# A change to a kernel

A Trainium2 kernel in Tile. Each change is traced through the code before it is run; then its result is given, and at the end why.

## The inputs

From the reference program:

~~~python
D_MODEL = 1024
BATCH = 1
SEQ = 512
DEPTH = 2
DEC_BATCH = 8
DEC_SEQ = 8
PAST_LEN = 2048
PAGE_SIZE = 128
RET_HEADS = 8
RET_DK = 64
RET_DV = 128
RET_CHUNK = 128
SWA_HEADS = 8
SWA_KV_HEADS = 2
SWA_GROUP = SWA_HEADS // SWA_KV_HEADS
SWA_HD = 64
WINDOW = 128
MEM_HEADS = 4
MEM_HD = 128
N_MEM = 256
D_FF = 4 * D_MODEL
ROPE_THETA = 10000.0
LN_EPS = 1e-5
GN_EPS = 1e-5
ALPHA = (2 * DEPTH) ** 0.25
BETA = (8 * DEPTH) ** -0.25
RET_QK_W = RET_HEADS * RET_DK
RET_V_W = RET_HEADS * RET_DV
SWA_Q_W = SWA_HEADS * SWA_HD
SWA_KV_W = SWA_KV_HEADS * SWA_HD
MEM_W = MEM_HEADS * MEM_HD
IN_WIDTHS = (RET_QK_W, RET_QK_W, RET_V_W, RET_V_W, SWA_Q_W, SWA_KV_W, SWA_KV_W, MEM_W, D_MODEL, D_MODEL, D_MODEL)
IN_IS_VALUE = (False, False, True, False, False, False, True, False, False, False, False)
IN_W = sum(IN_WIDTHS)
IN_OFFSETS = [int(o) for o in np.cumsum(IN_WIDTHS)[:-1]]
kernel_name = 'hybrid_retention_sinkswa_memxattn_step'
F32 = jnp.float32
~~~

The reference program's inputs, by name, type and shape:

~~~text
x_prompt: float32 [1, 512, 1024]
x_sample: float32 [8, 8, 1024]
state_ret: float32 [2, 8, 8, 64, 128]
cache_swa_k: float32 [2, 8, 128, 2, 64]
cache_swa_v: float32 [2, 8, 128, 2, 64]
cache_mem_k: float32 [2, 8, 256, 4, 128]
cache_mem_v: float32 [2, 8, 256, 4, 128]
mem_prompt: float32 [1, 256, 1024]
w_in: float32 [2, 1024, 7424]
w_br_ret: float32 [2, 1024, 1024]
w_br_swa: float32 [2, 512, 1024]
w_br_mem: float32 [2, 512, 1024]
w_out: float32 [2, 1024, 1024]
w_mem_kv: float32 [2, 1024, 1024]
attn_sinks: float32 [2, 8]
ret_gn_g: float32 [2, 8, 128]
ln1_g: float32 [2, 1024]
ln1_b: float32 [2, 1024]
w_up: float32 [2, 1024, 4096]
w_down: float32 [2, 4096, 1024]
ln2_g: float32 [2, 1024]
ln2_b: float32 [2, 1024]
~~~

## The kernel

This version passes the check below. Parts that the changes do not touch are left out, as marked.

~~~python
import numpy as np
import concourse.bass as bass
import concourse.bacc as bacc
import concourse.tile as tile
from concourse import mybir
from concourse.bass_utils import run_bass_kernel_spmd
F32 = mybir.dt.float32
F32R = mybir.dt.float32r
I32 = mybir.dt.int32
AF = mybir.ActivationFunctionType
ALU = mybir.AluOpType
AX = mybir.AxisListType
PSUM = bass.MemoryType.PSUM
DRAM = bass.MemoryType.DRAM
P = 128
D = 1024
SEQ = 512
DEPTH = 2
NB = 8
NT = 8
PAST = 2048
EPS = 1e-5
ALPHA = (2 * DEPTH) ** 0.25
NG = {"A": 288, "B": 288}
OFF = {"A": 0, "B": 288}
POFF = {"A": 32, "B": 0}
# ... lines 27 to 32 stand in the diff
EARLY = 0.4
EARLY_PE = -0.8
LEAD = 4.0
DN_SKEW = 7
START = 3
STEP = 2
CAP_M = 4
# ... lines 40 to 45 stand in the diff
    ("rq", "rk", "rv", "rg", "sq", "sk", "sv", "mq", "gr", "gs", "gm"),
    (0, 512, 1024, 2048, 3072, 3584, 3712, 3840, 4352, 5376, 6400)))
def head_perm():
    n = np.arange(64)
    q, r = n // 32, n % 32
    return np.where(r < 16, q * 16 + r, 32 + q * 16 + (r - 16))
def gammas():
    return 1.0 - np.exp2(-5.0 - np.arange(8, dtype=np.float64))
def unit_order():
    o = [("mk", m) for m in range(4)] + [("mv", i) for i in range(4)]
    for p in range(4):
        o += [("rk", p), ("rq", p), ("rv", p, 0), ("rv", p, 1), ("rg", 2 * p), ("rg", 2 * p + 1)]
    o += [("sv", 0), ("sk", 0)] + [("sq", m) for m in range(4)]
    for m in range(8):
        o += [("gr", m), ("br", m)]
    o += [("mq", m) for m in range(4)]
    for g, b in (("gs", "bs"), ("gm", "bm")):
# ... lines 63 to 70 stand in the diff
    wall = np.empty((DEPTH * UNITS, P, 8, P), np.float32)
    perm = head_perm()
    swa_rows = np.concatenate([
        np.concatenate([np.arange(64) + i * 64, np.arange(64) + (4 + i) * 64]) for i in range(4)])
    def full(w, cols):
        return w[:, cols].reshape(8, P, P).transpose(1, 0, 2)
    def half(w, i):
        a = w[:, i * 256:(i + 1) * 256].reshape(4, P, 2, P)
        return a.transpose(1, 2, 0, 3).reshape(P, 8, P)
    for l in range(DEPTH):
        wb_swa = w_br_swa[l][swa_rows]
        for u, key in enumerate(order):
            k, m = key[0], key[1]
            if k in ("rq", "rk"):
                c = COLS[k] + np.concatenate([(2 * m) * 64 + perm, (2 * m + 1) * 64 + perm])
                v = full(w_in[l], c)
            elif k == "sq":
                c = COLS[k] + np.concatenate([m * 64 + perm, (4 + m) * 64 + perm])
                v = full(w_in[l], c)
            elif k == "sk":
                v = full(w_in[l], COLS[k] + np.concatenate([perm, 64 + perm]))
            elif k in ("sv", "rg", "mq", "gr", "gs", "gm"):
                v = full(w_in[l], COLS[k] + m * P + np.arange(P))
            elif k == "rv":
                c = COLS[k] + m * 256 + np.arange(256)
                i = key[2]
                a = w_in[l][i * 512:(i + 1) * 512][:, c].reshape(4, P, 256)
                v = a.transpose(1, 0, 2).reshape(P, 8, P)
            elif k == "mk":
                v = full(w_mem_kv[l], m * P + np.arange(P))
            elif k == "mv":
                a = w_mem_kv[l][m * 256:(m + 1) * 256, 512:].reshape(2, P, 512)
                v = a.transpose(1, 0, 2).reshape(P, 8, P)
            elif k == "br":
                v = full(w_br_ret[l], m * P + np.arange(P))
            elif k == "bs":
                v = half(wb_swa, m)
            elif k == "bm":
                v = half(w_br_mem[l], m)
# ... lines 110 to 118 stand in the diff
    perm = head_perm()
    g = gammas()
    half = 32
    inv = (10000.0 ** (-np.arange(half) / half)).astype(np.float32)
    pos = by_group(np.arange(SEQ), np.tile(PAST + np.arange(NT), NB)).astype(np.float32)
    ang = (pos[:, None] * inv[None, :]).astype(np.float32)
    cos = np.cos(ang.astype(np.float64)).astype(np.float32)
    sin = np.sin(ang.astype(np.float64)).astype(np.float32)
    n = np.arange(64)
    f = perm % 32
    first = (n % 32) < 16
    cosT = cos[:, f].T
    sinT = np.where(first[:, None], -sin[:, f].T, sin[:, f].T)
    rope = np.stack([np.tile(cosT, (2, 1)), np.tile(sinT, (2, 1))], 1).astype(np.float32)
    j = np.arange(P)[:, None]
    i = np.arange(P)[None, :]
    js = np.arange(64)[:, None]
    i_s = np.arange(64)[None, :]
    rc = np.zeros((4, P, 512), np.float32)
    for p in range(4):
        for e in range(2):
            gh = g[2 * p + e]
            rc[p, :, e * P:(e + 1) * P] = np.where(i >= j, 0.125 * gh ** np.maximum(i - j, 0), 0.0)
            rc[p, e * 64:(e + 1) * 64, 256:384] = gh ** (np.arange(P) + 1.0)
            same = (js // 8 == i_s // 8) & (i_s >= js)
            rc[p, :64, 384 + e * 64:448 + e * 64] = np.where(same, 0.125 * gh ** np.maximum(i_s - js, 0), 0.0)
# ... lines 145 to 153 left out
    vm[:] = ((np.arange(P) % 32) // 8)[:, None] == np.arange(4)[None, :]
# ... lines 155 to 160 left out
    kk = np.arange(256)[None, :]
    qq = np.arange(P)[:, None]
    c["wm"] = np.where((kk <= qq + P) & (kk > qq), 0.0, NEG)
    pr = np.arange(P)
    tq = (pr % 8)[:, None]
    bq = (pr // 32)[:, None]
    ck = np.arange(P)[None, :]
    nk = np.arange(32)[None, :]
    c["sm"] = np.concatenate([np.where(ck > tq, 0.0, NEG),
                              np.where((nk // 8 == bq) & (nk % 8 <= tq), 0.0, NEG)], 1)
    mm = (np.arange(32)[None, :] // 8) == np.arange(4)[:, None]
    c["mm"] = np.tile(mm.reshape(1, 128).astype(np.float64), (P, 1))
    off, parts, o = {}, [], 0
    for k, v in c.items():
        off[k] = (o, o + v.shape[1])
        o += v.shape[1]
        parts.append(v.astype(np.float32))
    return rope, rc, np.ascontiguousarray(np.concatenate(parts, 1)), off
# ... lines 179 to 214 stand in the diff
    return 8 if l == DEPTH - 1 else DN_SKEW
class Clock:
    HOP = 0.15
    def __init__(self):
        self.te = dict.fromkeys(("tensor", "vector", "scalar", "gpsimd", "sync", "dma"), 0.0)
        self.mem = {}
    @property
    def now(self):
        return self.te["tensor"]
    @staticmethod
    def span(ap):
        step, rows = ap.ap[0]
        lo, p0 = ap.offset % step, ap.offset // step
        return lo, lo + sum((n - 1) * abs(st) for st, n in ap.ap[1:]) + 1, p0, p0 + rows
    def last(self, ap, kinds, eng=None):
        lo, hi, p0, p1 = self.span(ap)
        t = 0.0
        for l, h, q0, q1, kind, end, e in self.mem.get(ap.tensor.name, ()):
# ... lines 233 to 236 left out
        lo, hi, p0, p1 = self.span(ap)
# ... lines 238 to 267 left out
    def op(self, eng, fn, out, ins, kw, store):
        te = self.te
        start = max([te[eng], self.last(out, "w" if store else "wr", eng)] + [self.last(i, "w", eng) for i in ins])
        if fn == "dma_start":
            te[eng] = start + {"gpsimd": 1.04, "scalar": 0.05, "sync": 0.05}[eng]
            go = max(te["dma"], start + (2.7 if eng == "gpsimd" else 1.1))
# ... lines 274 to 304 left out
class Filler:
# ... lines 306 to 308 left out
        self.gens = []
        self.tick = None
        self.late = []
    def add(self, gen, lane=0):
        self.gens.append([gen, self.clock.now, lane])
        self.gens.sort(key=lambda r: r[2])
    def later(self, fn, wait, *aps):
        self.late.append((self.t + wait, fn, aps))
    def flush(self, upto=None):
        due = [x for x in self.late if upto is None or x[0] <= upto or self.ok(x[2])]
        self.late = [x for x in self.late if x not in due]
        for _, f, _ in due:
# ... lines 321 to 325 left out
    def advance(self, dt):
        self.t += dt
        busy = set()
        for rec in list(self.gens):
            if rec[2] in busy:
                continue
            busy.add(rec[2])
            while rec in self.gens and rec[2] < 5 and self.ok(rec[1]):
                self.step(rec)
        self.flush(self.t)
        if self.tick is not None:
            self.tick()
        te = self.clock.te
        if self.gens and self.gens[0][2] == 5 and self.ok(self.gens[0][1]) \
                and max(te["scalar"], te["vector"]) < self.clock.now + 0.3:
            self.step(self.gens[0])
    def step(self, rec):
        try:
            v = next(rec[0])
# ... lines 345 to 350 stand in the diff
                self.step(rec)
    def drain(self):
        self.flush()
        while self.gens:
            busy = set()
            for rec in list(self.gens):
                if rec[2] in busy:
                    continue
                busy.add(rec[2])
                self.step(rec)
class Builder:
    def __init__(self, nc, tc, I, O, coff, pools):
        self.tc, self.I, self.O, self.coff = tc, I, O, coff
        self.clock = Clock()
        self.nc = Engines(nc, self.clock)
        self.sb, self.ps, self.dr = pools
        self.n = 0
        self.fill = Filler(self.clock)
# ... lines 369 to 377 stand in the diff
        self.n += 1
        if bufs is None:
            tag, bufs = "T", N_T
        return self.sb.tile(shape, dt, tag=tag, name=f"{tag}{self.n}", bufs=bufs)
    def dram(self, shape):
        self.n += 1
        return self.dr.tile(shape, F32, tag=f"d{self.n}", name=f"d{self.n}", bufs=1)
    def bank(self, tag):
        self.n += 1
        t = self.ps.tile([P, 512], F32, tag=tag, name=f"p{tag}{self.n}", bufs={"g": 3, "a": 5}[tag])
        if tag == "g":
            self.banks.append(t.tensor.name)
            if len(self.banks) > 3:
                te = self.clock.te
# ... lines 392 to 398 stand in the diff
        return self.tile([P, n], tag=tag, bufs=2)
    def warm(self):
        self.qz = self.tile([P, 2, 320], tag="qz", bufs=1)
        for e in range(2):
            self.nc.vector.memset(self.qz[:, e], 0.0)
        ps = self.bank("a")
        for _ in range(WARM):
            self.nc.tensor.matmul(ps[:, 0:128], lhsT=self.qz[:, 0, 0:128], rhs=self.qz[:, 0, 0:128], start=True,
# ... lines 407 to 409 left out
    def consts(self):
        self.ones = self.tile([P, P], F32R, tag="ones", bufs=1)
        t = self.u(P)
        self.nc.vector.memset(t, 1.0 / D)
        self.nc.scalar.copy(self.ones, t)
        w = self.I["cst"].shape[1]
        self.cst = self.tile([P, w], tag="cst", bufs=1)
        self.rope = self.tile([P, 2, TOK], tag="rope", bufs=1)
        self.par = self.tile([P, DEPTH, 52], tag="par", bufs=1)
    def c(self, name, rows=P):
        a, b = self.coff[name]
        return self.cst[:rows, a:b]
    def soonest(self, choices, *ins):
        c = self.clock
        t = max([c.now] + [c.ready((i,)) for i in ins])
        return getattr(self.nc, min(choices, key=lambda x: max(c.te[x[0]], t) + x[1])[0])
    def pick(self, *ins, bias=0.0):
        n = ins[0].free_size()
        return self.soonest((("vector", 0.068 + n / 960.0 + bias), ("gpsimd", 0.15 + n / 480.0)), *ins)
    def rounded(self, hi, src):
        n = src.free_size()
        e = self.soonest((("scalar", 0.094 + n / 1200.0), ("vector", 0.2 + n / 1920.0)), src)
        (e.copy if e is self.nc.scalar else e.tensor_copy)(hi, src)
    def split_into(self, hi, lo, src, flexible=False):
        if flexible:
            self.rounded(hi, src)
        else:
            self.nc.scalar.copy(hi, src)
        e = self.pick(hi) if flexible else self.nc.vector
        e.tensor_tensor(lo, src, hi.bitcast(F32), ALU.subtract)
    def fetch(self, u):
        self.raw[u] = self.tile([P, 8, P])
# ... lines 442 to 469 stand in the diff
        self.split_next += 1
    def run(self, steps, cap=3):
        self.cap = cap
        last = {}
        for i, (units, *_) in enumerate(steps):
            for u in units:
                last[u] = i
        for i, (units, fn, tick) in enumerate(steps):
            while units and self.split_next <= max(units):
                self.feed()
# ... lines 480 to 499 stand in the diff
        n = NG[g]
        def fn():
            ps = self.bank("g")[:, :n]
            self.gemm(ps, u, list(slots), lambda i: (X[g]["h"][i // 4][:, i % 4, :], X[g]["l"][i // 4][:, i % 4, :]))
            evac(g, ps)
# ... lines 505 to 510 stand in the diff
        r = {}
        for g in "AB":
            r[g] = {"h": [], "l": []}
            for k in "hl":
                for j in range(nt):
                    r[g][k].append(self.tile([P, 4, NG[g]], F32R))
        return r
    def load_x(self, X):
        sync = self.nc.sync
        raws = []
        def part(g, j):
            raw = self.tile([P, 4, NG[g]])
            sync.dma_start(raw, self.I["xT"][:, 4 * j:4 * j + 4, OFF[g]:OFF[g] + NG[g]])
            raws.append((g, raw))
        def const(*names):
            for k in names:
                sync.dma_start(getattr(self, k), self.I[k])
        todo = [lambda: part("A", 0), lambda: part("A", 1), lambda: const("cst"), lambda: part("B", 0),
                lambda: part("B", 1), lambda: const("rope", "par")]
        def split():
            for i in range(4):
                while i >= len(raws):
                    yield 0.5
                g, raw = raws[i]
                yield (raw,)
                X.setdefault(g, {"h": [], "l": []})
                h = self.tile([P, 4, NG[g]], F32R)
                lo = self.tile([P, 4, NG[g]], F32R)
                self.split_into(h, lo, raw, True)
                X[g]["h"].append(h)
                X[g]["l"].append(lo)
# ... lines 542 to 552 left out
    def start(self):
        M = self.M = {}
# ... lines 555 to 557 left out
        raw = [self.tile([P, 8, P]) for _ in range(START)]
# ... lines 559 to 568 left out
        for h, o, r, src in parts:
            self.nc.sync.dma_start(r, src)
        for h, o, r, src in parts:
# ... lines 572 to 576 left out
    def first(self, evac):
        M = self.M
        def fn():
            ps = [self.bank("g")[:, :256] for _ in range(START)]
            for k in range(0, 8, 2):
                for u in range(START):
                    for s in (k, k + 1):
                        (hi, lo), xh, xl = self.w[u], M["h"][s // 4][:, s % 4, :], M["l"][s // 4][:, s % 4, :]
                        self.nc.tensor.matmul(ps[u], lhsT=hi[:, s, :], rhs=xh, start=(s == 0), stop=False)
                        self.nc.tensor.matmul(ps[u], lhsT=lo[:, s, :], rhs=xh, start=False, stop=False)
                        self.nc.tensor.matmul(ps[u], lhsT=hi[:, s, :], rhs=xl, start=False, stop=(s == 7))
                    if k < 6:
                        self.fill.advance(6 * mm_us(256))
                    else:
                        evac(u, ps[u])
        return (list(range(START)), fn, 6 * mm_us(256))
    def rsqrt(self, out, v, n):
        V = self.nc.vector
# ... lines 595 to 598 left out
        for _ in range(3):
# ... lines 600 to 602 left out
    def norm_ev(self, g, y, l, gi, eps, out, scale=None, bias=1.0):
        nc = self.nc
        V, S, T, G = nc.vector, nc.scalar, nc.tensor, nc.gpsimd
        n = NG[g]
        st = {}
# ... lines 608 to 638 left out
        def last():
# ... lines 640 to 664 left out
            rb = r.unsqueeze(1).to_broadcast([P, 2, n])
# ... lines 666 to 689 left out
            step = 1 if out is None else STEP
            wait = ()
            for i in range(0, 4, step):
                yield wait + tuple(z[i:i + step])
# ... lines 694 to 713 left out
        def ev(m, ps):
            yt = y[m // 4][:, m % 4, :]
# ... lines 716 to 721 left out
            if m == 0:
                st["acc"] = self.tile([P, n], tag="acc" + g, bufs=1)
# ... lines 724 to 731 left out
            if m == 4:
                st["s2"] = self.tile([P, 512], tag={"A": "s", "B": "rc"}[g], bufs=1)[:, :n]
# ... lines 734 to 749 left out
        ev.st = st
# ... lines 751 to 755 left out
        V = self.nc.vector
# ... lines 757 to 761 left out
    def retention(self, l, p, qk, rv, rvs, sg, GR):
        nc = self.nc
        V, S, T = nc.vector, nc.scalar, nc.tensor
# ... lines 765 to 767 left out
        rc = self.tile([P, 512], tag="rc", bufs=1)
# ... lines 769 to 771 left out
        st = self.small(18, "rst")
# ... lines 773 to 861 left out
        ps = [self.bank("a"), self.bank("a")]
# ... lines 863 to 910 left out
        ps = [self.bank("a"), self.bank("a")]
# ... lines 912 to 921 left out
        for g_ in "AB":
            src = wt[:, :, OFF[g_]:OFF[g_] + NG[g_]]
# ... lines 924 to 929 left out
        V, S = nc.vector, nc.scalar
# ... lines 931 to 960 left out
    def swa_prompt(self, l, c, sq, sk, sv, SW):
        nc = self.nc
        V, S, T = nc.vector, nc.scalar, nc.tensor
# ... lines 964 to 970 left out
        sb = [self.tile([P, 4, w]) for _ in range(2)]
# ... lines 972 to 1022 left out
        ps = self.bank("a")
# ... lines 1024 to 1030 left out
    def swa_sample(self, l, sq, sk, svs, SW):
        nc = self.nc
        V, S, T = nc.vector, nc.scalar, nc.tensor
# ... lines 1034 to 1038 left out
        sb = self.tile([P, 4, 160])
# ... lines 1040 to 1062 left out
        ps = self.bank("a")
# ... lines 1064 to 1092 left out
    def mem_prompt(self, h, mq, mk, mv, ME):
        nc = self.nc
        V, S, T = nc.vector, nc.scalar, nc.tensor
# ... lines 1096 to 1100 left out
        for i, g in enumerate("AB"):
            src, hi = mq[g][:, h, POFF[g]:POFF[g] + 256], q[:, 0, i * 256:(i + 1) * 256]
# ... lines 1103 to 1141 left out
        ps = self.bank("a")
# ... lines 1143 to 1157 left out
    def mem_sample(self, kt, l, f, mq, ME):
        nc = self.nc
        V, S, T = nc.vector, nc.scalar, nc.tensor
        ident = self.c("ident")
        sc = 128.0 ** -0.5
        mm = self.c("mm").rearrange("p (b c) -> p b c", b=4)
# ... lines 1164 to 1169 left out
        ps = self.bank("a")
# ... lines 1171 to 1188 left out
        ps = self.bank("a")
# ... lines 1190 to 1192 left out
        for kb in range(2):
            yield (ps[:, kb * P:(kb + 1) * P],)
            for b in range(4):
                V.tensor_tensor(pz[:, kb, b].rearrange("p (h c) -> p h c", h=4),
                                ps[:, kb * P:(kb + 1) * P].rearrange("p (h c) -> p h c", h=4),
                                mm[:, b].unsqueeze(1).to_broadcast([P, 4, 32]), ALU.mult)
        po = self.bank("a")
        for b in range(4):
# ... lines 1201 to 1206 left out
            if b < 2:
                vt.append(self.mem_load("mcv", l, f * 4 + b + 2))
        o = self.u(P)
        yield (po,)
        V.tensor_scalar(o, po[:, 0:P], den, None, ALU.mult)
        yield Pe((o,))
        ps = self.bank("a")
        T.transpose(ps[:, 0:P], o, ident)
        yield (ps[:, 0:P],)
        yield from self.hi_lo(ME[g]["h"][0][:, :, cs], ME[g]["l"][0][:, :, cs],
                              ps[:, 0:P].rearrange("p (h c) -> p h c", h=4))
    def layer(self, l, X):
# ... lines 1219 to 1225 stand in the diff
        mkd = self.dram([P, 4, 256])
        mvd = self.dram([P, 2, 512])
        if l == 0:
            self.xs = self.dram([P, 8, TOK])
        steps = []
        def mk_ev(m, ps):
            S.copy(mk[:, m, :], ps)
        def mk_step(m):
            def fn():
                ps = self.bank("g")[:, :256]
                self.gemm(ps, uid["mk", m], list(range(8)),
                          lambda i: (M["h"][i // 4][:, i % 4, :], M["l"][i // 4][:, i % 4, :]))
                mk_ev(m, ps)
            return ([uid["mk", m]], fn, 6 * mm_us(256))
        if l == 0:
            steps.append(self.first(mk_ev))
        steps += [mk_step(m) for m in range(0 if l else START, 4)]
        mvps = {}
        def mv_step(i):
            def fn():
                if i == 0:
                    mvps[0], mvps[1] = self.bank("g"), self.bank("g")
                hi, lo = self.w[uid["mv", i]]
                hi = hi.rearrange("p (k a) c -> p k (a c)", k=2)
                lo = lo.rearrange("p (k a) c -> p k (a c)", k=2)
                for t in range(2):
                    for k in range(2):
                        kk = 2 * i + k
                        xh = M["h"][kk // 4][:, kk % 4, t * P:(t + 1) * P]
                        xl = M["l"][kk // 4][:, kk % 4, t * P:(t + 1) * P]
                        T.matmul(mvps[t], lhsT=xh, rhs=hi[:, k], start=(kk == 0), stop=False)
                        T.matmul(mvps[t], lhsT=xh, rhs=lo[:, k], start=False, stop=False)
                        T.matmul(mvps[t], lhsT=xl, rhs=hi[:, k], start=False, stop=(kk == 7))
                    if t == 0:
                        self.fill.advance(6 * mm_us(512))
                if i == 3:
                    for t in range(2):
                        S.copy(mv[:, t, :], mvps[t])
                    nc.gpsimd.dma_start(self.O["mv"][l], mv)
                    nc.gpsimd.dma_start(mvd, mv)
                    nc.gpsimd.dma_start(mkd, mk)
# ... lines 1267 to 1280 left out
        GR = {g: {"h": [], "l": []} for g in "AB"}
        xs = self.tile([P, 8, P], F32R)
# ... lines 1283 to 1288 left out
        for p in range(4):
            if p % 2 == 0:
                for g in "AB":
                    for k in "hl":
                        GR[g][k].append(self.tile([P, 4, NG[g]], F32R))
            qk = self.tile([P, 2, TOK])
            rv = self.tile([P, 4, 256])
# ... lines 1296 to 1298 left out
            def rope_ev(idx, qk=qk):
                def ev(g, ps):
                    self.rope_evac(ps, qk[:, idx, OFF[g]:OFF[g] + NG[g]], OFF[g], NG[g])
# ... lines 1302 to 1307 left out
            def rv_step(ts, p=p, rv=rv, rvs=rvs):
                us = [uid["rv", p, 0], uid["rv", p, 1]]
                def fn():
                    ps = self.bank("g")
                    for n, t in enumerate(ts):
                        g = "A" if t < 2 else "B"
                        a = POFF[g] + t % 2 * P
                        o = ps[:, n * 256:(n + 1) * 256]
                        for kk in range(8):
                            hi, lo = self.w[us[kk // 4]]
                            wh = hi.rearrange("p (k a) c -> p k (a c)", k=4)[:, kk % 4]
                            wl = lo.rearrange("p (k a) c -> p k (a c)", k=4)[:, kk % 4]
                            if t < 4:
                                xh = X[g]["h"][kk // 4][:, kk % 4, a:a + P]
                                xl = X[g]["l"][kk // 4][:, kk % 4, a:a + P]
                                T.matmul(o, lhsT=xh, rhs=wh, start=(kk == 0), stop=False)
                                T.matmul(o, lhsT=xh, rhs=wl, start=False, stop=False)
                                T.matmul(o, lhsT=xl, rhs=wh, start=False, stop=(kk == 7))
                            else:
                                T.matmul(o, lhsT=xs[:, kk], rhs=wh, start=(kk == 0), stop=False)
                                T.matmul(o, lhsT=xs[:, kk], rhs=wl, start=False, stop=(kk == 7))
                            if kk % 2:
                                self.fill.advance((6 if t < 4 else 4) * mm_us(256))
                    if ts[0] < 4:
                        S.copy(rv[:, ts[0]:ts[-1] + 1, :], ps.rearrange("p (t c) -> p t c", c=256))
                    else:
                        t = self.u(256)
                        S.copy(t[:64], ps[64:, :256])
                        V.tensor_tensor(rvs, ps[:64, :256], t[:64], ALU.add)
# ... lines 1337 to 1340 left out
            def rg_ev(e, sg=sg):
                def ev(g, ps):
                    t = self.tt()[:, :NG[g]]
                    S.activation(t, ps, AF.Tanh, scale=0.5)
                    V.scalar_tensor_tensor(sg[:, e, OFF[g]:OFF[g] + NG[g]], t, 1.0, ps, ALU.add, ALU.mult)
# ... lines 1346 to 1351 left out
        steps = []
# ... lines 1353 to 1357 left out
        def sv_ev(g, ps):
# ... lines 1359 to 1361 left out
            def gen():
# ... lines 1363 to 1375 left out
        def sk_ev(g, ps):
            o = OFF[g]
            self.rope_evac(ps, sk[:, o:o + NG[g]], o, NG[g])
            if g == "B":
                def gen():
# ... lines 1381 to 1400 left out
        self.fill.drain()
# ... lines 1402 to 1407 left out
        def gate_ev(m):
            def ev(g, ps):
                t = self.tt()[:, :NG[g]]
                S.activation(t, ps, AF.Tanh, scale=0.5)
                ts[m, g] = t
            return ev
        def br_ev(m):
            def ev(g, ps):
                V.scalar_tensor_tensor(mg[m // 4][g][:, m % 4, :], ts.pop((m, g)), 1.0, ps, ALU.add, ALU.mult)
            return ev
        steps = []
# ... lines 1419 to 1422 left out
        mk, mv = [], []
# ... lines 1424 to 1434 left out
        steps = []
# ... lines 1436 to 1440 left out
        self.fill.drain()
# ... lines 1442 to 1447 left out
        for gen in mem:
            self.fill.add(gen, 3)
        def add_ev(m, final=None):
            def ev(g, ps):
                w = self.u(NG[g])
                V.scalar_tensor_tensor(w, ts.pop((m, g)), 1.0, ps, ALU.add, ALU.mult)
                dst = mg[m // 4][g][:, m % 4, :]
                if final is None:
                    V.tensor_tensor(dst, dst, w, ALU.add)
                else:
                    V.tensor_tensor(w, dst, w, ALU.add)
                    h = final[g]["h"][m // 4][:, m % 4, :]
                    S.copy(h, w)
                    lo = final[g]["l"][m // 4][:, m % 4, :]
                    self.fill.later(lambda: V.tensor_tensor(lo, w, h.bitcast(F32), ALU.subtract), 1.5, h)
            return ev
        steps = []
# ... lines 1465 to 1473 left out
        def load_y():
            src = self.I["xT"] if l == 0 else self.xs
# ... lines 1476 to 1479 left out
        steps = []
        for i in range(4):
            if i == 3:
                steps.append(([], load_y, 0.0))
            for m in (2 * i, 2 * i + 1):
                steps += self.both(uid["gm", m], X, gate_ev(m))
            if i == 0:
                steps.append(([], lambda: [self.fill.finish(gen) for gen in mem], 0.0))
            for e in range(2):
                steps += self.both(uid["bm", i], ME, add_ev(2 * i + e, M2), range(4 * e, 4 * e + 4))
        self.run(steps)
        del ME
        def skewed(keys, src, ev, skew, order="AB"):
            n = len(keys) - skew
            r = []
            for m in range(n):
                r += self.both(uid[keys[m]], src, ev(m))
            for g in order:
                r += [self.mstep(uid[keys[m]], g, src, ev(m)) for m in range(n, len(keys))]
            return r
        S.preload_act_table_set("natural_log_exp_and_others")
        X1 = {g: {"h": [], "l": []} for g in "AB"}
        n1 = {g: self.norm_ev(g, y[g], l, 0, 4 * EPS, X1, 2 * ALPHA) for g in "AB"}
        def wo_ev(m):
            def ev(g, ps):
                if (m, g) == (7, "B"):
                    self.fill.finish(n1["A"].st["last"])
                n1[g](m, ps)
            return ev
# ... lines 1509 to 1556 stand in the diff
                self.fill.add(self.load_mem(self.M), 5)
            self.run(skewed(keys, H, lambda m: lambda g, ps: n2[g](m, ps), dn_skew(l), "AB" if X2 else "BA"),
                     7 if X2 else 8)
            self.before = {g: lambda g=g: n2[g].st["last"] for g in "AB"}
        return X2
    def lazy(self, step, gen):
        def fn():
            self.fill.finish(gen())
            step[1]()
        return (step[0], fn, step[2])
def kernel(**inputs):
    a = {k: np.asarray(v) for k, v in inputs.items()}
    perm = head_perm()
    inv_perm = np.argsort(perm)
    rope, rc, cst, coff = make_consts()
    x = by_group(a["x_prompt"][0], a["x_sample"].reshape(64, D))
    ar = {}
    ar["wall"] = pack_weights(*(a[k] for k in ("w_in", "w_br_ret", "w_br_swa", "w_br_mem", "w_out", "w_mem_kv",
                                               "w_up", "w_down")))
    ar["xT"] = x.reshape(TOK, 8, P).transpose(2, 1, 0)
    ar["memT"] = a["mem_prompt"][0].reshape(256, 8, P).transpose(2, 1, 0)
    ar["rope"], ar["rc"], ar["cst"] = rope, rc, cst
    par = np.zeros((P, DEPTH, 52), np.float32)
    for l in range(DEPTH):
        for i, k in enumerate(("ln1_g", "ln1_b", "ln2_g", "ln2_b")):
# ... lines 1582 to 1605 left out
    I = {k: nc.dram_tensor("in_" + k, v.shape, F32, kind="ExternalInput").ap() for k, v in ar.items()}
    O = {k: nc.dram_tensor("out_" + k, s, F32, kind="ExternalOutput").ap() for k, s in outs.items()}
    with tile.TileContext(nc) as tc:
        with tc.tile_pool(name="sb", bufs=1) as sb, tc.tile_pool(name="ps", bufs=1, space=PSUM) as ps, \
                tc.tile_pool(name="dr", bufs=1, space=bass.MemoryType.DRAM) as dr:
            with tc.manual_schedule():
                B = Builder(nc, tc, I, O, coff, (sb, ps, dr))
# ... lines 1613 to 1615 left out
                X = {}
# ... lines 1617 to 1620 left out
                for l in range(DEPTH):
                    X = B.layer(l, X)
                B.fill.drain()
# ... lines 1624 to 1631 left out
    mk = o["mk"].transpose(0, 2, 1, 3).reshape(DEPTH, 1, 256, 4, P)
    mv = o["mv"].transpose(0, 2, 1, 3).reshape(DEPTH, 1, 256, 4, P)
# ... lines 1634 to 1640 left out
~~~

## The check

Each version is built for the chip and then run in the instruction-level simulator with its race detector on. The run must end, and the outputs must be finite and agree with the reference within bounds. A version can fail by a data race, a semaphore race, a deadlock, NaN or inf, wrong values, a read of memory that it has not written, or a refusal by the build. The simulator fills memory that was never written with NaN and refuses most reads of bytes that still belong to an earlier tile. Tile gives a tile its slot at its first write; tiles of one tag take their slots in the order in which the code first writes them, while other ready work may be reordered; a deadlock over slots is found when the kernel is built.

## Change 1, to the kernel above

~~~diff
--- before.py
+++ after.py
@@ -27,6 +27,7 @@
 SOFF = {"A": 0, "B": 256}
 TOK = SEQ + NB * NT
 UNITS = 154
+ORDER_DH = (0, 2, 1, 3)
 SKEW_WO = 8
 SKEW_UP = 8
 LOOK = 24.0
@@ -40,6 +41,7 @@
 WARM = 8
 XFROM = 5
 N_T = 38
+BLOCKS = 7
 SHUF = [(i + 16) % 32 for i in range(32)]
 NEG = -1.0e30
 COLS = dict(zip(
@@ -63,8 +65,13 @@
         for i in range(4):
             o += [(g, 2 * i), (g, 2 * i + 1), (b, i)]
     o += [("wo", m) for m in range(8)]
-    for c in range(4):
-        o += [("up", c, m) for m in range(8)] + [("dn", c, m) for m in range(8)]
+    o += [("up", m) for m in range(8)] + [("dh", 0, j) for j in ORDER_DH]
+    for q in range(2, 8):
+        for j in range(2):
+            o += [("ua", q, j), ("ub", q, j)]
+            if q < 7:
+                o += [("dh", q - 1, k) for k in ORDER_DH[2 * j:2 * j + 2]]
+    o += [("dn", m) for m in range(8)]
     return o
 def pack_weights(w_in, w_br_ret, w_br_swa, w_br_mem, w_out, w_mem_kv, w_up, w_down):
     order = unit_order()
@@ -110,9 +117,18 @@
             elif k == "wo":
                 v = full(w_out[l], m * P + np.arange(P))
             elif k == "up":
-                v = full(w_up[l], (m * 8 + key[2]) * P + np.arange(P))
+                v = full(w_up[l], m * P + np.arange(P))
+            elif k in ("ua", "ub"):
+                f, g = (full(w_up[l], (m * 4 + 2 * key[2] + i) * P + np.arange(P)) for i in range(2))
+                if k == "ub":
+                    f, g = g, f
+                v = np.concatenate([f[:, :4], g[:, 4:]], 1)
+            elif k == "dh":
+                rows = w_down[l][m * 512:(m + 1) * 512]
+                v = np.concatenate([rows[:, (2 * key[2] + i) * P:(2 * key[2] + i + 1) * P].reshape(4, P, P).transpose(1, 0, 2)
+                                    for i in range(2)], 1)
             else:
-                v = full(w_down[l][m * 1024:(m + 1) * 1024], key[2] * P + np.arange(P))
+                v = full(w_down[l][3072:], m * P + np.arange(P))
             wall[l * UNITS + u] = v
     return wall
 def make_consts():
@@ -179,36 +195,36 @@
 def by_group(prompt, sample):
     return np.concatenate([sample[:32], prompt, sample[32:]], 0)
 def mm_us(n):
-    return n / 2400.0 + 0.0025
-def plan():
-    a, b, c = 24 * mm_us(NG["A"]), 24 * mm_us(NG["B"]), 24 * mm_us(256)
-    t, out = 0.0, []
-    order = unit_order()
+    return n / 2400.0 + 0.0134
+def items():
+    r = []
     for l in range(DEPTH):
-        i = 0
-        while i < UNITS:
-            k = order[i][0]
-            if k in ("mk", "mv"):
-                out.append(t)
-                t += c
-            elif l and order[i] == ("rk", 0):
-                out += [t, t + a]
-                t += 2 * (a + b)
-                i += 1
-            elif k == "rv":
-                out += [t, t]
-                t += 4.67 * c
-                i += 1
-            elif order[i] in (("wo", 8 - SKEW_WO), ("up", 0, 0), ("dn", 3, 8 - dn_skew(l))):
-                s = {"dn": dn_skew(l), "wo": SKEW_WO, "up": SKEW_UP}[k]
-                for j in range(s):
-                    out.append(t)
-                    t += a if k != "dn" or l < DEPTH - 1 else b
-                t += s * (b if k != "dn" or l < DEPTH - 1 else a)
-                i += s - 1
-            else:
-                out.append(t)
-                t += a + b
+        for i, k in enumerate(unit_order()):
+            u = l * UNITS + i
+            if k[0] == "ua":
+                r += [(u + 1, (l,) + k, b) for b in range(BLOCKS)]
+            elif k[0] != "ub":
+                r.append((u, (l,) + k, None))
+    return r
+def plan(todo):
+    n, c = 24 * mm_us(288), 24 * mm_us(256)
+    t, out, i = 0.0, [], 0
+    while i < len(todo):
+        l, k, m = todo[i][1][0], todo[i][1][1], todo[i][1][2]
+        skew = {("wo", 8 - SKEW_WO): SKEW_WO, ("up", 0): SKEW_UP, ("dn", 8 - dn_skew(l)): dn_skew(l)}.get((k, m), 0)
+        if l and (k, m) == ("rk", 0):
+            skew = 2
+        if skew:
+            out += [t + j * n for j in range(skew)]
+            t += 2 * skew * n
+            i += skew
+        elif k == "rv":
+            out += [t, t]
+            t += 4.67 * c
+            i += 2
+        else:
+            out.append(t)
+            t += {"mk": c, "mv": c, "ua": n / 2}.get(k, 2 * n)
             i += 1
     return out
 def dn_skew(l):
@@ -345,6 +361,10 @@
             rec[1] = self.clock.now + v if isinstance(v, float) else v
         except StopIteration:
             self.gens.remove(rec)
+    def idle(self, gen):
+        return all(rec[0] is not gen for rec in self.gens)
+    def push(self, gen):
+        self.step(next(rec for rec in self.gens if rec[0] is gen))
     def finish(self, gen):
         for rec in list(self.gens):
             while rec[0] is gen and rec in self.gens:
@@ -369,9 +389,11 @@
         self.banks = []
         self.raw, self.w = {}, {}
         self.dma_next = self.split_next = 0
-        self.done = -1
         self.cap = 4
-        self.use = plan()
+        self.items = items()
+        self.item = {(k, b): i for i, (u, k, b) in enumerate(self.items)}
+        self.use = plan(self.items)
+        self.live = {}
         self.between = iter(())
         self.fill.tick = self.tick
     def tile(self, shape, dt=F32, tag="T", bufs=None):
@@ -392,7 +414,7 @@
                 te["tensor"] = max(te["tensor"], self.clock.free(self.banks[-4]))
         return t
     def u(self, n=288):
-        return self.tile([P, 288], tag="u", bufs=5)[:, :n]
+        return self.tile([P, 288], tag="u", bufs=7)[:, :n]
     def tt(self):
         return self.tile([P, 288], tag="t", bufs=4)
     def small(self, n, tag):
@@ -442,28 +464,57 @@
         self.nc.sync.dma_start(self.raw[u], self.I["wall"][u])
         if u >= XFROM:
             next(self.between, lambda: None)()
-    def split(self, u):
+    def split(self, i):
+        u, k, b = self.items[i]
+        if b is not None:
+            self.w[i] = self.block(u, b)
+            self.live[i] = 1
+            return
         raw = self.raw.pop(u)
-        k = unit_order()[u % UNITS]
         hi = self.tile([P, 8, P], F32R)
         lo = self.tile([P, 8, P], F32R)
-        if k[0] in ("up", "dn"):
+        if k[1] in ("up", "dn", "dh"):
             self.nc.scalar.copy(hi, raw)
             self.nc.scalar.activation(lo, raw, AF.Copy, scale=-1.0)
             self.nc.gpsimd.dma_start(lo, raw, accum_op=ALU.add)
         else:
             self.split_into(hi, lo, raw, True)
-        self.w[u] = (hi, lo)
+        self.w[i] = (hi, lo)
+        self.live[i] = 2
+    def block(self, u, b):
+        V = self.nc.vector
+        ra, rb = self.raw[u - 1], self.raw[u]
+        if b == 1:
+            sa, sb = self.tile([P, 8, P]), self.tile([P, 4, P])
+            self.raw[u, "s"] = sa, sb
+            V.tensor_tensor(sa.rearrange("p (e s) c -> p e s c", e=2), ra.rearrange("p (e s) c -> p e s c", e=2),
+                            rb[:, 0:4].unsqueeze(1).to_broadcast([P, 2, 4, P]), ALU.add)
+            V.tensor_tensor(sb, sa[:, 4:8], ra[:, 0:4], ALU.add)
+        elif b > 1:
+            sa, sb = self.raw[u, "s"]
+        if b == 6:
+            V.tensor_tensor(rb[:, 0:4], sb, rb[:, 4:8], ALU.add)
+        src = (ra[:, 0:4], b and sb, b and sa[:, 0:4], b and sa[:, 4:8], rb[:, 4:8], ra[:, 4:8], rb[:, 0:4])[b] \
+            if b else ra[:, 0:4]
+        w = self.tile([P, 8, P], F32R)
+        self.nc.scalar.copy(w[:, 0:4], src)
+        V.tensor_tensor(w[:, 4:8], src, w[:, 0:4].bitcast(F32), ALU.subtract)
+        if b == 6:
+            del self.raw[u - 1], self.raw[u], self.raw[u, "s"]
+        return w[:, 0:4], w[:, 4:8]
     def tick(self):
-        n, u = len(self.use), self.split_next
-        if u >= n or u - self.done > self.cap or self.use[u] > self.fill.t + LOOK:
+        n, i = len(self.use), self.split_next
+        if i >= n or self.use[i] > self.fill.t + LOOK:
+            return
+        if sum(self.live.values()) + (2 if self.items[i][2] is None else 1) > 2 * self.cap:
             return
         c = self.clock
-        urgent = self.use[u] < self.fill.t + LEAD
+        u = self.items[i][0]
+        urgent = self.use[i] < self.fill.t + LEAD
         if urgent or c.te["scalar"] < c.now + 0.3 and (u not in self.raw or c.ready((self.raw[u],)) < c.now):
             self.feed()
     def feed(self):
-        while self.dma_next <= min(self.split_next + 2, len(self.use) - 1):
+        while self.dma_next <= min(self.items[self.split_next][0] + 2, DEPTH * UNITS - 1):
             self.fetch(self.dma_next)
             self.dma_next += 1
         self.split(self.split_next)
@@ -480,20 +531,20 @@
             fn()
             for u in units:
                 if last[u] == i:
-                    self.done = max(self.done, u)
+                    self.live.pop(u, None)
                     self.w.pop(u, None)
             if tick:
                 self.fill.advance(tick)
-    def gemm(self, ps, u, slots, xs):
+    def gemm(self, ps, u, slots, xs, first=True):
         hi, lo = self.w[u]
         mm = self.nc.tensor.matmul
         n = len(slots)
         cols = ps.shape[1]
         for i, s in enumerate(slots):
             xh, xl = xs(i)
-            mm(ps, lhsT=hi[:, s, :], rhs=xh, start=(i == 0), stop=False)
-            mm(ps, lhsT=lo[:, s, :], rhs=xh, start=False, stop=False)
-            mm(ps, lhsT=hi[:, s, :], rhs=xl, start=False, stop=(i == n - 1))
+            mm(ps, lhsT=hi[:, s, :], rhs=xh, start=(first and i == 0), stop=False, skip_group_check=not first)
+            mm(ps, lhsT=lo[:, s, :], rhs=xh, start=False, stop=False, skip_group_check=not first)
+            mm(ps, lhsT=hi[:, s, :], rhs=xl, start=False, stop=(i == n - 1), skip_group_check=not first)
             if i % 2 and i < n - 1:
                 self.fill.advance(6 * mm_us(cols))
     def mstep(self, u, g, X, evac, slots=range(8)):
@@ -505,6 +556,61 @@
         return ([u], fn, 6 * mm_us(n))
     def both(self, u, X, evac, slots=range(8)):
         return [self.mstep(u, g, X, evac, slots) for g in "AB"]
+    def pair_steps(self, key, XT, evac):
+        V, S = self.nc.vector, self.nc.scalar
+        st = {}
+        def step(b, fn):
+            it = self.item[key, b]
+            def go():
+                z = fn()
+                self.gemm(z[0], it, range(4), lambda i: XT[b](i), z[1])
+                z[2]()
+            return ([it], go, 6 * mm_us(288))
+        def bank(k, tag):
+            st[k] = self.bank(tag)[:, :288]
+            return st[k]
+        def sub(k, a, b):
+            st[k] = self.u()
+            V.tensor_tensor(st[k], a, b, ALU.subtract)
+        def e0():
+            st["s1"] = self.u()
+            S.copy(st["s1"], st["z"])
+        def e1():
+            sub("w", st.pop("v"), st.pop("s1"))
+        def e2():
+            sub("v7", st["w"], st["x"])
+        def e3():
+            sub("o", st.pop("v7"), st["y"])
+            evac(1, "B", st.pop("o"))
+        def e4():
+            evac(0, "A", st.pop("z"))
+        def e5():
+            sub("o", st["w"], st.pop("x"))
+            evac(1, "A", st.pop("o"))
+        def e6():
+            sub("o", st.pop("y"), st.pop("w"))
+            evac(0, "B", st.pop("o"))
+        return [step(0, lambda: (bank("z", "g"), True, e0)), step(1, lambda: (bank("v", "g"), True, e1)),
+                step(2, lambda: (bank("x", "a"), True, e2)), step(3, lambda: (bank("y", "a"), True, e3)),
+                step(4, lambda: (st["z"], False, e4)), step(5, lambda: (st["x"], False, e5)),
+                step(6, lambda: (st["y"], False, e6))]
+    def sums(self, y, T):
+        V, S = self.nc.vector, self.nc.scalar
+        for h in range(2):
+            q = slice(2 * h, 2 * h + 2)
+            b11, b21, b12, b22 = y["A"][0][:, q], y["A"][1][:, q], y["B"][0][:, q], y["B"][1][:, q]
+            r = [self.tile([P, 4, 288]) for _ in range(2)]
+            t = [[self.tile([P, 4, 288], F32R) for _ in range(2)] for _ in range(2)]
+            V.tensor_tensor(r[0][:, 2:4], b22, b12, ALU.subtract)
+            V.tensor_tensor(r[0][:, 0:2], b11, b12, ALU.subtract)
+            V.tensor_tensor(r[1][:, 0:2], r[0][:, 2:4], b11, ALU.add)
+            V.tensor_tensor(r[1][:, 2:4], r[1][:, 0:2], b21, ALU.subtract)
+            T.append(t)
+            for i in range(2):
+                yield (r[i],)
+                S.copy(t[i][0], r[i])
+                yield (t[i][0],)
+                V.tensor_tensor(t[i][1], r[i], t[i][0].bitcast(F32), ALU.subtract)
     def pair_tiles(self, dt=F32):
         return {g: self.tile([P, 4, NG[g]], dt) for g in "AB"}
     def feat_tiles(self, nt):
@@ -1219,7 +1325,7 @@
         nc = self.nc
         V, S, T = nc.vector, nc.scalar, nc.tensor
         ident = self.c("ident")
-        uid = {k: l * UNITS + i for i, k in enumerate(unit_order())}
+        uid = {k: self.item[(l,) + k, None] for k in unit_order() if k[0] not in ("ua", "ub")}
         M = self.M
         mk = self.tile([P, 4, 256])
         mv = self.tile([P, 2, 512])
@@ -1509,48 +1615,77 @@
         self.run(skewed([("wo", m) for m in range(8)], M2, wo_ev, SKEW_WO), SKEW_WO + 1)
         del M2
         X2 = None if l == DEPTH - 1 else {g: {"h": [], "l": []} for g in "AB"}
-        for c in range(4):
-            H = self.feat_tiles(2)
-            def up_ev(m, H=H):
-                def ev(g, ps):
-                    r = self.u(NG[g])
-                    S.activation(r, ps, AF.Relu)
-                    h = H[g]["h"][m // 4][:, m % 4, :]
-                    S.activation(r, r, AF.Square)
-                    self.rounded(h, r)
-                    lo = H[g]["l"][m // 4][:, m % 4, :]
-                    self.fill.later(lambda: self.pick(r, h).tensor_tensor(lo, r, h.bitcast(F32), ALU.subtract),
-                                    4.0 if m < 6 else 1.5, h)
-                return ev
-            steps = []
-            if c == 0:
-                for m, g in [(m, g) for g in "AB" for m in range(SKEW_UP)] \
-                        + [(m, g) for m in range(SKEW_UP, 8) for g in "AB"]:
-                    steps.append(self.lazy(self.mstep(uid["up", c, m], g, X1, up_ev(m)), lambda g=g: n1[g].st["last"]))
-                self.run(steps, SKEW_UP)
-                self.fill.drain()
-            else:
-                for m in range(8):
-                    steps += self.both(uid["up", c, m], X1, up_ev(m))
-                self.run(steps, 5)
-                if c < 3:
-                    k = ("swk", "swv")[c - 1]
-                    nc.gpsimd.dma_start(self.O[k + "_c"][l], self.I[k + "_n"][l])
-            def ev(m, c=c):
+        def up_ev(m, H):
+            def ev(g, ps):
+                r = self.u(NG[g]) if ps.space == PSUM else ps
+                S.activation(r, ps, AF.Relu)
+                h = H[g]["h"][0][:, m % 4, :]
+                S.activation(r, r, AF.Square)
+                self.rounded(h, r)
+                lo = H[g]["l"][0][:, m % 4, :]
+                self.fill.later(lambda: self.pick(r, h).tensor_tensor(lo, r, h.bitcast(F32), ALU.subtract),
+                                4.0 if m % 8 < 6 else 1.5, h)
+            return ev
+        H = [self.feat_tiles(1), self.feat_tiles(1)]
+        steps = []
+        for m, g in [(m, g) for g in "AB" for m in range(SKEW_UP)] \
+                + [(m, g) for m in range(SKEW_UP, 8) for g in "AB"]:
+            steps.append(self.lazy(self.mstep(uid["up", m], g, X1, up_ev(m, H[m // 4])), lambda g=g: n1[g].st["last"]))
+        self.run(steps, SKEW_UP)
+        self.fill.drain()
+        Ts = []
+        tg = self.sums(y, Ts)
+        def dh(q, k, src):
+            def ev(m):
                 def e(g, ps):
-                    yt = y[g][m // 4][:, m % 4, :]
-                    if c == 0:
+                    if q == 0:
+                        while len(Ts) <= (m % 4) // 2 and not self.fill.idle(tg):
+                            self.fill.push(tg)
+                        yt = y[g][m // 4][:, m % 4, :]
                         V.scalar_tensor_tensor(yt, yt, ALPHA, ps, ALU.mult, ALU.add)
                     else:
+                        yt = y[g][m // 4][:, m % 4, :]
                         V.tensor_tensor(yt, yt, ps, ALU.add)
                 return e
-            keys = [("dn", c, m) for m in range(8)]
-            if c < 3:
-                steps = []
-                for m in range(8):
-                    steps += self.both(uid[keys[m]], H, ev(m))
-                self.run(steps, 5)
-                continue
+            r = []
+            for e in range(2):
+                r += self.both(uid["dh", q, k], src, ev(2 * k + e), range(4 * e, 4 * e + 4))
+            return r
+        self.fill.add(tg, 2)
+        steps = []
+        for k in ORDER_DH:
+            steps += dh(0, k, H[0])
+        self.run(steps, 5)
+        self.fill.finish(tg)
+        del tg
+        def part(g, j):
+            return lambda i: (X1[g]["h"][j][:, i, :], X1[g]["l"][j][:, i, :])
+        def tsum(a, b):
+            return lambda i: tuple(Ts[i // 2][a][e][:, 2 * b + i % 2, :] for e in range(2))
+        XT = [part("A", 0), tsum(1, 0), tsum(0, 1), tsum(0, 0), part("A", 1), tsum(1, 1), part("B", 1)]
+        for k in "hl":
+            X1["B"][k][0] = None
+        H.pop(0)
+        for q in range(2, 8):
+            H.append(self.feat_tiles(1))
+            steps = []
+            for j in range(2):
+                def pev(i, g, ps, j=j, q=q):
+                    up_ev(2 * j + i, H[-1])(g, ps)
+                steps += self.pair_steps((l, "ua", q, j), XT, pev)
+                if q < 7:
+                    for k in ORDER_DH[2 * j:2 * j + 2]:
+                        steps += dh(q - 1, k, H[0])
+            self.run(steps, 4)
+            if q < 7:
+                H.pop(0)
+            if 2 < q < 5:
+                k = ("swk", "swv")[q - 3]
+                nc.gpsimd.dma_start(self.O[k + "_c"][l], self.I[k + "_n"][l])
+        del Ts, XT, X1
+        H = {g: {k: [h[g][k][0] for h in H] for k in "hl"} for g in "AB"}
+        if True:
+            keys = [("dn", m) for m in range(8)]
             n2 = {g: self.norm_ev(g, y[g], l, 16, EPS, X2, bias=0.0 if g == "A" and X2 is None else 1.0) for g in "AB"}
             if X2 is not None:
                 self.M = {}
~~~

### Trace

1. The hunks, in order:
   - Constants: `ORDER_DH`, `BLOCKS = 7`.
   - Unit order and packing: `up` 8 units, `dh` half-column units for q=0..5, `ua`/`ub` pairs for q=2..7, and `dn` rows from 3072.
   - `items`/`plan`: one item per block, with a new rate.
   - Filler: `idle`, `push`.
   - Builder: `live` replaces `done`; `u` goes from 5 to 7 bufs.
   - `split`, `block`, `tick`, `feed`: tag `T` (38 slots) carries raw, `sa`, `sb` and weight tiles.
   - `gemm`: a `first` flag.
   - `pair_steps` (banks `g`, `g`, `a`, `a`) and `sums` (`T` tiles).
   - `layer`: the new feed-forward.

2. Unit count. Up to `wo` nothing changes. Afterwards there are 8 up, 24 `dh` (six q of four), 24 `ua`/`ub` and 8 `dn`, which is 64, the same as 4×16. `UNITS = 154` holds. `dh` covers rows 0..3071, and `dn` covers 3072..4095 from the last two H entries (q=6 and 7). This closes.

3. Does the seven-product algebra give the right outputs? `ra` holds A11 and A22. `rb` holds A21 in slots 0:4 and A12 in 4:8. Then `sa` is (A11+A21, A22+A21) and `sb` is A11+A21+A22. At b=6, `rb[:, 0:4]` becomes the sum of all four. `sums` gives B11-B12, B22-B12, B11-B12+B22 and that last minus B21, and `XT` picks them as T2, T3, -T1, T4.
   - w = v - z = A11(B22-B12) + (A21+A22)(B11-B12+B22).
   - w - x - y = A21·B12 + A22·B22, which is evac(1,"B").
   - w - (x + A22·T4) = A21·B11 + A22·B21, which is evac(1,"A").
   - (y + sum·B22) - w = A11·B12 + A12·B22, which is evac(0,"B").
   - z + A12·B21 is evac(0,"A").
   
   All four are correct.

4. Is reading z, x and y in mid-accumulation safe? Each has its own 2 KiB bank, and the second `gemm` uses `start=False`. The Trainium skill's PSUM page states that a first_mm matmul clears the written bits, that an unflagged matmul adds where the bit is set, and that a synchronised mid-group read is allowed. Step 0 set the bits and no other group starts in that bank. Each `sub` has only one PSUM input. This closes.

5. `u` slots: one pair allocates s1, w, v7, o, r, o, o, which is seven. `w` lives from e1 to e6, and its slot is free again by the next pair's e1. The deferred low parts fire within 4 µs, while a pair alone lasts 7×1.6 = 11.2 µs. This closes.

6. Tag `T` has 38 slots. Are they enough in the first `dh` phase, `self.run(steps, 5)`?
   - Long-lived: X1 8, y 4, and H as two `feat_tiles(1)` sets of 4, which is 8. Total 20.
   - `sums` adds `t`, 4 per half, so 8 that stay in `Ts`, plus 2 for `r`.
   - `tick` allows `2 * self.cap` = 10 weight tiles.
   - `feed` fetches to `items[...][0] + 2`. For a `ua` item the index is already the `ub` unit, so ra, rb and the next two `dh` raws are resident (4). From b=1, `sa` and `sb` add 2.

7. Does LOOK hold the weights lower? `plan` charges a `dh` 2n = 6.4 µs and a block 1.6 µs. At the start of the third `dh`, 12.8 µs remain, and blocks 0..6 are used at 12.8 to 22.4 µs, all under 24. The limit is therefore `live`: dh3 and dh4 hold 4, so six blocks may follow. `use` does not stop them.

8. The sum near the last `dh`, after `Ts` has two entries: X1 8 + y 4 + H 8 + Ts 8 = 28. Adding its own weights (2), blocks 0..5 (6), four raws and sa/sb gives 28+2+6+6 = 42, over 38. `H.pop(0)` and `X1["B"][k][0] = None` come only after that run, so H0 and two X1 tiles cannot be returned earlier.

9. Could a later release feed the waiting first write? The last `dh`'s weights return 2 slots, and H0 returns 4 only when all its matmuls are done. `block` emits `scalar.copy(w[:, 0:4], src)` and then a vector subtract into the same tile. If the copy has no slot, the vector subtract waits. `tc.manual_schedule()` makes each engine issue its instructions in the order written, so any evacuation written later waits behind it.
   
   One `dh` has four steps (two e, two groups), each with a `g` bank, and `g` has 3. Its fourth step needs the first step's evacuation, `V.scalar_tensor_tensor(yt, yt, ALPHA, ps, ALU.mult, ALU.add)`. If that evacuation is behind the subtract, the cycle is: copy waits for a slot, slot for the matmuls, matmul for a bank, bank for the vector queue, vector for the copy.

10. Is the split early enough? `tick` runs about every 0.8 µs and, unless the item is urgent, needs the modelled scalar time below now + 0.3. In a `dh` the scalar queue carries only splits and the `sums` copies, so lookahead reaches its limit well before the last `dh`'s first evacuation. The exact modelled times rest on left-out Clock lines.

11. Does the steady state escape? For `run(steps, 4)`: X1 6 + y 4 + Ts 8 + H old 4 and new 4 = 26, weights 8, raws 4, sa/sb 2. That is 40, again over 38. With both `dh` units of a pair split (4 weights) and sa/sb present, block 2 of the next pair makes 26+7+6 = 39. It therefore waits for the first `dh` to end, with its subtract possibly ahead of that `dh`'s evacuations. The same cycle applies.

12. Remaining places. `del tg` leaves an empty cell, read only when q is 0. `rb[:, 0:4]` is overwritten at b=6 after its read at b=1. `ps.space` on a sliced operand depends on the builder, so nothing printed decides it.

13. Algebra, accumulation flags, unit numbering and `u` slots hold. The weak point is tag `T`: printed lifetimes ask for 40 to 42 tiles against 38, and the slots needed return only after evacuations queued behind the blocked split. A slot deadlock at build is the likeliest first failure. The doubt is the hidden clock, which could delay the splits.

Verdict before the run: it deadlocks (chance of passing: 36 in 100).

### Result

The version deadlocked.

~~~text
DeadlockException: Deadlock detected!
Tile pg1144_8180 (needed by I-8181, InstMatmult from kernel.py::308) is waiting for a slot of tag 'g' of pool 'ps' (bufs=3); all of that tag's slots are held by pg1137_8123, pg1140_8146, pg1143_8166.
Tile T1127_8054 (needed by I-8132, InstTensorTensor from kernel.py::308) is waiting for a slot of tag 'T' of pool 'sb' (bufs=38); all of that tag's slots are held by T1005_7146, T1006_7147, T1007_7148, T1008_7149, T1035_7388, T1036_7389, T1037_7390, T1038_7391, T1039_7392, T1040_7393, T1041_7394, T1042_7395, T1065_7525, T1067_7527, T1101_7895, T1102_7897, T1103_7898, T1108_7962, T1109_7964, T1110_7965, T1115_7995, T1116_7996, T1117_7997, T1118_7998, T1123_8050, T1124_8051, T1125_8052, T1126_8053, T1128_8059, T1129_8061, T1130_8063, T1131_8073, T1132_8074, T1133_8077, T923_6566, T924_6567, T925 [cut]
If the tiles on a line above must be live at the same time, raise bufs= for their tag or give some of them another tag.
  line 1743, in kernel: with tile.TileContext(nc) as tc:
~~~

## Trying a fix

Steps 8 and 9 found the shortage and cycle. All 38 T slots are held; `T1127`, the last `t` of `sums`, stalls vector I-8132, so `pg1137`, `pg1140`, `pg1143` stay undrained and `pg1144` waits. Sums must finish first; step 11's excess needs the same smaller lookahead.

~~~diff
--- before.py
+++ after.py
@@ -1653,9 +1653,9 @@
             return r
         self.fill.add(tg, 2)
+        self.fill.finish(tg)
         steps = []
         for k in ORDER_DH:
             steps += dh(0, k, H[0])
-        self.run(steps, 5)
-        self.fill.finish(tg)
+        self.run(steps, 3)
         del tg
         def part(g, j):
@@ -1672,10 +1672,10 @@
             for j in range(2):
                 def pev(i, g, ps, j=j, q=q):
-                    up_ev(2 * j + i, H[-1])(g, ps)
+                    up_ev(4 + 2 * j + i, H[-1])(g, ps)
                 steps += self.pair_steps((l, "ua", q, j), XT, pev)
                 if q < 7:
                     for k in ORDER_DH[2 * j:2 * j + 2]:
                         steps += dh(q - 1, k, H[0])
-            self.run(steps, 4)
+            self.run(steps, 3)
             if q < 7:
                 H.pop(0)
~~~

Early sums peak near 37 tiles. Both loops then hold 26 long-lived tiles, four raws, `sa`, `sb` and at most six weight tiles: exactly 38. The 4 + shift gives the last pair the 1.5 wait, since layer 1's `dn` starts with B and reaches slot 6 after about 3.2, before 4.0. There is no spare slot, and left-out clock rules or a race in the new blocks could still fail it. Chance of passing: 72 in 100.

The patched version passed the check.

The run confirms that the patched version builds and passes; it was not run on a chip. The patch cures the slot shortage by lowering real demand. It gives up part of the lookahead and the overlap of `sums` with the first `dh` phase. "Sums must finish first" is too strong: a still smaller cap could also make room. The delay hunk was not tested alone: `flush` may emit a low part before 4.0 through `self.ok`. The early `finish` and the smaller caps were not tested apart either. "At most six weight tiles" bounds only what `tick` may add under a cap of 3. The up run has a cap of 8, and `LOOK` lets it split all four `dh` units, so the first loop can begin with eight weight tiles. Only the raws of `ua` and `ub` are then resident, without `sa` and `sb`, which makes 26 + 8 + 2 = 36, or 37 with the last `r` tile while `sums` finishes. Parts of the kernel and its clock are left out, so it rests on the run that no other place needs mending.

## Why change 1 failed

The deciding rule comes from the stated slot order: a tile takes its slot at its first write, in code order. A first write is therefore safe only if enough earlier tiles can reach their last use without waiting for it. Here the stalled write belongs to a generator that yields between its writes, so `feed` can place raws, `sa`, `sb` and block weights before it.

Before the change there was no `Ts`, `sa` or `sb`. In the feed-forward runs with a cap of 5, X1, y and H took at most 20 slots, the cap allowed ten weight tiles, and the raws took about three, which stayed within 38.

On a chip. The build stops while the instructions are being ordered, so no program exists and nothing reaches a chip.

The trace in hindsight. The verdict was right. Steps 6 to 9 decided it: tag `T`, the first `dh` run, the written order on the vector queue and three `g` banks.

- Step 9, "copy waits for a slot": the message names an `InstTensorTensor`, and T1127 fits the low half in `sums`, not a block weight. Step 13's "blocked split" repeats the error.
- Step 8, "two X1 tiles cannot be returned earlier": the holder list leaves room for six X1 tiles, and nothing reads `X1["B"][k][0]` after the up run. Its 42, repeated in step 13, becomes 40, and the 20 of step 6, which also counts eight X1 tiles, becomes 18. The actual stall came earlier, with four `dh` weights, two blocks and T1127 still missing.

Step 10 rested on left-out Clock lines. Step 11's later cycle with cap 4 was not run; the patched version uses 3 there. Step 12's `ps.space` doubt is settled: the patched version keeps that line and passes.

To carry over. When a change adds prefetch to a shared slot tag, count the holders at each blocked first write, including those of generators that yield between their writes. Then check whether evacuations queued behind that write release the slots or banks it needs.
